# A change to a kernel

A Trainium2 kernel in Tile. Each change is traced through the code before it is run; then its result is given, and at the end why.

## The inputs

From the reference program:

~~~python
D_MODEL = 1024
BATCH = 1
SEQ = 256
DEPTH = 2
N_MIXERS = 2
PLE_DIM = 256
FFN_HIDDEN = ((8 * D_MODEL // 3 + 255) // 256) * 256
DA_HEADS = 8
DA_HEAD_DIM = D_MODEL // (2 * DA_HEADS)
Q_BLOCK = 128
NA_HEADS = 16
NA_HEAD_DIM = D_MODEL // NA_HEADS
GRID_W = 64
NA_KR = 8
NA_KC = 16
NORM_EPS = 1e-6
SUBLN_EPS = 1e-5
DEPTH_2 = 1
N_META = 16
D_MIX = D_MODEL
HEAD_DIM = 64
D_ATTN = D_MIX // 2
N_ATTN_HEADS = D_ATTN // HEAD_DIM
D_CONV = D_MIX - D_ATTN
N_CONV_GROUPS = D_CONV // HEAD_DIM
CONV_WIDTH = 3
D_FF = 4 * D_MODEL
EPS = 1e-5
NEG_INF = -1e30
D_IN_PROJ = 3 * D_ATTN + N_ATTN_HEADS + 3 * D_CONV
_drawn_inputs = setup_inputs
def setup_inputs(seed=0):
    out = dict(first_inputs(seed))
    for name, value in second_inputs(seed + 1).items():
        if name != "x":
            out[name + "_2"] = value
    return out
def setup_inputs(seed=0):
    import zlib
    import numpy as np
    out = dict(_drawn_inputs(seed))
    spreads = {}
    factors = {'norm_ple': 4.416,
     'da_lambda_k1': 8.0,
     'da_lambda_q2': 8.0,
     'out_norm_g_2': 3.834,
     'norm_mlp_g_2': 3.586,
     'final_norm_g_2': 2.697}
    for name, (base, spread) in spreads.items():
        noise = np.random.default_rng([zlib.crc32(name.encode()), seed]).standard_normal(out[name].shape)
        drawn = base * np.exp(spread * noise) if base else spread * noise
        out[name] = __import__('jax').numpy.asarray(drawn.astype(out[name].dtype))
    for name, factor in factors.items():
        out[name] = (out[name] * factor).astype(out[name].dtype)
    return out
~~~

## The kernel

This version passes the check below. Parts that the changes do not touch are left out, as marked.

~~~python
from contextlib import ExitStack
import concourse.bass as bass
import concourse.tile as tile
from concourse import mybir
from concourse._compat import with_exitstack
F32 = mybir.dt.float32
F32R = mybir.dt.float32r
AF = mybir.ActivationFunctionType
ALU = mybir.AluOpType
AX = mybir.AxisListType
PSUM = bass.MemoryType.PSUM
D = 1024
T = 256
NK = 8
FH = 2816
NFB = FH // 128
NMETA = 16
L2 = T + NMETA
NHALF = 313
RAWB = 8
HB = 6
LA = HB - 2
VEC = {}
def _vec_layout():
    o = 0
    for name, n in (
        ("nmix0", 8), ("nmix1", 8), ("nffn0", 8), ("nffn1", 8), ("nple0", 8), ("nple1", 8),
        ("nfin", 8), ("nmix2", 8), ("nmlp2", 8), ("nfin2", 8), ("subln", 1), ("bq", 8), ("bk", 8),
        ("ong", 8), ("cw", 12), ("bf", 1), ("lam", 4),
    ):
        VEC[name] = (o, n)
        o += n
    return o
NVEC = _vec_layout()
C_ID, C_DIST, C_MASK, C_IND, NCST = 0, 128, 640, 1184, 1186
class WeightStream:
    def __init__(self, nc, W, rawp, hp):
        self.nc, self.W, self.rawp, self.hp = nc, W, rawp, hp
        self.plan = []
        self.raw, self.parts = {}, {}
        self.ndma = self.nconv = 0
    def load_to(self, n):
        while self.ndma < min(n, NHALF):
            j = self.ndma
            t = self.rawp.tile([128, 1024], F32, tag="raw", name=f"raw{j}")
            self.nc.sync.dma_start(out=t, in_=self.W[j])
            self.raw[j] = t
            self.ndma += 1
    def conv_to(self, n):
        nc = self.nc
        while self.nconv < min(n, NHALF):
            j = self.nconv
            self.load_to(j + 1)
            raw = self.raw.pop(j)
            hi = self.hp.tile([128, 1024], F32R, tag="whi", name=f"whi{j}")
            lo = self.hp.tile([128, 1024], F32R, tag="wlo", name=f"wlo{j}")
            nc.scalar.copy(out=hi, in_=raw)
            nc.vector.tensor_tensor(out=lo, in0=raw, in1=hi.bitcast(F32), op=ALU.subtract)
            self.parts[j] = (hi, lo)
            self.nconv += 1
            self.load_to(self.nconv + RAWB)
    def take(self, src, n=1):
        i = len(self.plan)
        j, s = divmod(i, 8)
        assert s + n <= 8
        for q in range(n):
            name, layer, r, c = src
            self.plan.append((name, layer, r, c + 128 * q))
        self.conv_to(j + 1 + LA)
        for old in [q for q in self.parts if q < j]:
            del self.parts[old]
        hi, lo = self.parts[j]
        return hi[:, 128 * s:128 * (s + n)], lo[:, 128 * s:128 * (s + n)]
@with_exitstack
def tile_two_block_transformer(
    ctx: ExitStack,
    tc: tile.TileContext,
    W: bass.AP,
# ... lines 79 to 86 left out
):
    nc = tc.nc
    pe, act, dve, pool = nc.tensor, nc.scalar, nc.vector, nc.gpsimd
    rawp = ctx.enter_context(tc.tile_pool(name="rawp", bufs=RAWB))
    hp = ctx.enter_context(tc.tile_pool(name="hp", bufs=HB))
    cp = ctx.enter_context(tc.tile_pool(name="cp", bufs=1))
    xp = ctx.enter_context(tc.tile_pool(name="xp", bufs=2))
    tp = ctx.enter_context(tc.tile_pool(name="tp", bufs=3))
    mmp = ctx.enter_context(tc.tile_pool(name="mmp", bufs=5, space=PSUM))
    axp = ctx.enter_context(tc.tile_pool(name="axp", bufs=3, space=PSUM))
    ws = WeightStream(nc, W, rawp, hp)
    def mm_bank(name="mm"):
        return mmp.tile([128, 512], F32, tag="mm", name=name)
    def aux_bank(name="aux"):
        return axp.tile([128, 512], F32, tag="aux", name=name)
    def tmp(tag, n=T, dt=F32, bufs=None):
        return tp.tile([128, n], dt, tag=tag, name=tag, **({"bufs": bufs} if bufs else {}))
    ctx.enter_context(tc.manual_schedule())
    pin = cp.tile([128, 2, 2, T], F32, name="pin")
    nc.sync.dma_start(out=pin[:, 0], in_=pT[0])
    ws.load_to(2)
    vec = cp.tile([128, NVEC], F32, name="vec")
    nc.sync.dma_start(out=vec, in_=vecs)
    h = [cp.tile([128, T], F32, name=f"h{k}") for k in range(NK)]
    for k in range(NK):
        nc.sync.dma_start(out=h[k], in_=xT[k])
    cs = cp.tile([128, C_DIST], F32, name="cs")
    nc.sync.dma_start(out=cs, in_=cst[:, :C_DIST])
    ws.load_to(5)
    ind = cp.tile([128, 2], F32, name="ind")
    nc.sync.dma_start(out=ind, in_=cst[:, C_IND:C_IND + 2])
    nc.sync.dma_start(out=pin[:, 1], in_=pT[1])
    meta = cp.tile([128, NK, NMETA], F32, name="meta")
    nc.sync.dma_start(out=meta, in_=metaT)
    ws.load_to(RAWB)
    ident = cs[:, C_ID:C_ID + 128]
    ones = cp.tile([128, 128], F32, name="ones")
    dve.memset(ones, 1.0)
    onesn = cp.tile([128, 2], F32, name="onesn")
    dve.memset(onesn, 1.0 / D)
    mhalf = cp.tile([128, 8], F32, name="mhalf")
    pool.memset(mhalf, -0.5)
    def V(name, k=0):
        o, n = VEC[name]
        return vec[:, o + k:o + k + 1]
    def mm3(ps, w, x, start, stop):
        wh, wl = w
        xh, xl = x
        pe.matmul(out=ps, lhsT=wh, rhs=xh, start=start, stop=False)
        pe.matmul(out=ps, lhsT=wl, rhs=xh, start=False, stop=False)
        pe.matmul(out=ps, lhsT=wh, rhs=xl, start=False, stop=stop)
    def gemm_steps(nk, cols, src, rhs, evict, first=4, n=T):
        nm = len(cols)
        groups = [list(range(min(first, nm)))] + [[m] for m in range(first, nm)]
        for g in groups:
            banks = {m: mm_bank(f"mm{m}") for m in g}
            for k in range(nk):
                for m in g:
                    def step(k=k, m=m, banks=banks):
                        name, layer, c = src(cols[m])
                        mm3(banks[m][:, :n], ws.take((name, layer, 128 * k, c)), rhs(k),
                            k == 0, k == nk - 1)
                        if k == nk - 1:
                            evict(m, banks[m])
                    yield step
    def run(steps, hooks=None):
        for i, s in enumerate(steps):
            s()
            if hooks and i in hooks:
                hooks[i]()
    class Norm:
        def __init__(self, g, eps, last=False):
            self.g, self.eps = g, eps
            self.acc = tmp("acc", bufs=2)
            self.x = {}
            self.last = last
        def block(self, k):
            if not self.last:
                self.x[k] = split_scaled(h[k], V(self.g, k), f"x{k}")
            self.sumsq(k)
        def sumsq(self, k):
            if k == 0:
                act.activation(out=self.acc, in_=h[k], func=AF.Square)
            else:
                sq = tmp("sq", bufs=2)
                act.activation(out=sq, in_=h[k], func=AF.Square)
                dve.tensor_tensor(out=self.acc, in0=self.acc, in1=sq, op=ALU.add)
        def col(self):
            self.r = col_rstd(self.acc, self.eps)
            self.dg = diag(self.r)
        def bcast(self):
            ps = bcast_mm(self.dg)
            self.rb = cp.tile([128, T], F32, tag="rb", name="rb", bufs=2)
            act.copy(out=self.rb, in_=ps[:, :T])
            return ps
        def rhs(self, k):
            return self.x[k]
    def split_scaled(src, gcol, tag, n=T):
        xh = xp.tile([128, L2], F32R, tag=f"h{tag}", name=f"h{tag}")
        xl = xp.tile([128, L2], F32R, tag=f"l{tag}", name=f"l{tag}")
        split_into(xh[:, :n], xl[:, :n], src, gcol)
        return xh[:, :n], xl[:, :n]
    def split_into(xh, xl, src, gcol):
        act.activation(out=xh, in_=src, func=AF.Copy, scale=gcol)
        dve.scalar_tensor_tensor(out=xl, in0=src, scalar=gcol, in1=xh.bitcast(F32),
                                 op0=ALU.mult, op1=ALU.subtract)
    def col_ms(acc):
        ps = aux_bank("colps")
        for tb in range(2):
            pe.matmul(out=ps[:, 2 * tb:2 * tb + 2], lhsT=acc[:, 128 * tb:128 * tb + 128],
                      rhs=onesn, start=True, stop=True)
        return ps[:, 0:4:2]
    def rpow(m, n=2, tag="rc"):
        r = cp.tile([128, 8], F32, tag=tag, name=tag, bufs=4)
        pool.tensor_tensor(out=r[:, :n], in0=m[:, :n], in1=mhalf[:, :n], op=ALU.pow)
        return r
    def col_rstd(acc, eps):
        ms = col_ms(acc)
        m = cp.tile([128, 8], F32, tag="mc", name="mc", bufs=4)
        dve.tensor_scalar(out=m[:, :2], in0=ms, scalar1=eps, scalar2=None, op0=ALU.add)
        return rpow(m)
    def diag(r):
        dg = tmp("dg", bufs=2)
        for tb in range(2):
            dve.tensor_scalar(out=dg[:, 128 * tb:128 * tb + 128], in0=ident,
                              scalar1=r[:, tb:tb + 1], scalar2=None, op0=ALU.mult)
        return dg
    def bcast_mm(dg):
        ps = aux_bank("bps")
        for tb in range(2):
            s = slice(128 * tb, 128 * tb + 128)
            pe.matmul(out=ps[:, s], lhsT=ones, rhs=dg[:, s], start=True, stop=True)
        return ps
    def transpose(out, in_):
        k = in_.shape[0]
        pe.transpose(out=out, in_=in_, identity=ident[:k, :k])
    proj = [cp.tile([128, T], F32, name=f"proj{k}") for k in range(NK)]
    def ple_proj(i):
        ph = tp.tile([128, 2, T], F32R, tag="ph", name="ph", bufs=1)
        pl = tp.tile([128, 2, T], F32R, tag="pl", name="pl", bufs=1)
        act.copy(out=ph, in_=pin[:, i])
        dve.tensor_tensor(out=pl, in0=pin[:, i], in1=ph.bitcast(F32), op=ALU.subtract)
        def evict(m, ps):
            act.copy(out=proj[m], in_=ps[:, :T])
        run(gemm_steps(2, range(8), lambda c: ("ple_w_proj", i, 128 * c),
                       lambda k: (ph[:, k], pl[:, k]), evict, first=1))
    def ffn(i, nm, nxt):
        with ExitStack() as es:
            fp = es.enter_context(tc.tile_pool(name=f"ffn{i}", bufs=1))
# ... lines 236 to 238 left out
            def evict(m, ps):
                w, b = order[m]
                if w == "ffn_w_gate":
                    g1 = tmp("t1")
                    dve.tensor_tensor(out=g1, in0=ps[:, :T], in1=nm.rb, op=ALU.mult)
                    s = tmp("t2")
                    act.activation(out=s, in_=g1, func=AF.Silu)
                    st[b] = s
                else:
                    hd = tmp("t3")
                    dve.tensor_tensor(out=hd, in0=ps[:, :T], in1=st.pop(b), op=ALU.mult)
                    hh = fp.tile([128, T], F32R, name=f"hh{b}")
                    hl = fp.tile([128, T], F32R, name=f"hl{b}")
                    act.copy(out=hh, in_=hd)
                    dve.tensor_tensor(out=hl, in0=hd, in1=hh.bitcast(F32), op=ALU.subtract)
                    hid[b] = (hh, hl)
            run(gemm_steps(NK, order, lambda c: (c[0], i, 128 * c[1]), nm.rhs, evict),
                {9: nm.col, 19: nm.bcast})
            def evict2(m, ps):
                t = tmp("t1")
                dve.tensor_tensor(out=t, in0=ps[:, :T], in1=nm.rb, op=ALU.mult)
                dve.tensor_tensor(out=h[m], in0=h[m], in1=t, op=ALU.add)
                nxt.block(m)
            run(gemm_steps(NFB, range(NK), lambda c: ("ffn_w_down", i, 128 * c),
                           lambda k: hid[k], evict2))
    def ple(i, nm, nxt):
        def evict(m, ps):
            g1 = tmp("t1")
            dve.tensor_tensor(out=g1, in0=ps[:, :T], in1=nm.rb, op=ALU.mult)
            s = tmp("t2")
            act.activation(out=s, in_=g1, func=AF.Sigmoid)
            t = tmp("t3")
            dve.tensor_tensor(out=t, in0=s, in1=proj[m], op=ALU.mult)
            dve.tensor_tensor(out=h[m], in0=h[m], in1=t, op=ALU.add)
            nxt.block(m)
        run(gemm_steps(NK, range(NK), lambda c: ("ple_w_gate", i, 128 * c), nm.rhs, evict),
            {9: nm.col, 19: nm.bcast})
    def out_proj(name, layer, parts, nxt):
        def evict(m, ps):
            dve.tensor_tensor(out=h[m], in0=ps[:, :T], in1=h[m], op=ALU.add)
            nxt.block(m)
        return gemm_steps(NK, range(NK), lambda c: (name, layer, 128 * c),
                          lambda k: parts[k], evict)
    def take_n(it, n):
        for _ in range(n):
            s = next(it, None)
            if s is None:
                return
            s()
    def v_natural(name, nm, evict):
        banks = [[mm_bank(f"v{tb}{n}") for n in range(2)] for tb in range(2)]
        for k in range(NK):
            xh, xl = nm.rhs(k)
            for n in range(2):
                wh, wl = ws.take((name, 0, 128 * k, 2 * D + 512 * n), 4)
                for tb in range(2):
                    s = slice(128 * tb, 128 * tb + 128)
                    ps = banks[tb][n]
                    pe.matmul(out=ps, lhsT=xh[:, s], rhs=wh, start=(k == 0), stop=False)
                    pe.matmul(out=ps, lhsT=xh[:, s], rhs=wl, start=False, stop=False)
                    pe.matmul(out=ps, lhsT=xl[:, s], rhs=wh, start=False, stop=(k == NK - 1))
            if k == 2:
                nm.col()
# ... lines 302 to 306 left out
    def diff_attention(nm, nxt):
        with ExitStack() as es:
            ap = es.enter_context(tc.tile_pool(name="da", bufs=3))
            dist = ap.tile([128, 2, T], F32, name="dist", bufs=1)
# ... lines 311 to 313 left out
            lp = ap.tile([128, 2], F32, name="lp", bufs=1)
            dve.tensor_tensor(out=lp, in0=vec[:, o0:o0 + 2], in1=vec[:, o0 + 2:o0 + 4], op=ALU.mult)
            lps = aux_bank("lps")
            pe.matmul(out=lps[:, :2], lhsT=ones, rhs=lp, start=True, stop=True)
            le = ap.tile([128, 2], F32, name="le", bufs=1)
            act.activation(out=le, in_=lps[:, :2], func=AF.Exp)
            lam = ap.tile([128, 1], F32, name="lam", bufs=1)
            lam_init = 0.8 - 0.6 * 1.0
            dve.tensor_scalar(out=lam, in0=le[:, 0:1], scalar1=le[:, 1:2], scalar2=lam_init,
                              op0=ALU.subtract, op1=ALU.add)
            sub8 = ap.tile([128, 1], F32, name="sub8", bufs=1)
            dve.tensor_scalar(out=sub8, in0=V("subln"), scalar1=1.0 - lam_init, scalar2=None,
                              op0=ALU.mult)
            vt = [ap.tile([128, D], F32, name=f"v{tb}", bufs=1) for tb in range(2)]
            def evict_v(tb, n, ps):
                act.activation(out=vt[tb][:, 512 * n:512 * n + 512], in_=ps, func=AF.Copy,
                               scale=nm.r[:, tb:tb + 1])
            v_natural("da_w_qkv", nm, evict_v)
            rb8 = ap.tile([128, T], F32, name="rb8", bufs=1)
            act.mul(out=rb8, in_=nm.rb, mul=-0.125)
            S = {}
            def project(i):
                qt = ap.tile([128, T], F32, tag="q", name="q")
                kt = ap.tile([128, T], F32, tag="k", name="k")
                def evict(m, ps):
                    dve.tensor_tensor(out=(qt, kt)[m], in0=ps[:, :T], in1=(rb8, nm.rb)[m],
                                      op=ALU.mult)
                run(gemm_steps(NK, range(2), lambda c: ("da_w_qkv", 0, D * c + 128 * i), nm.rhs,
                               evict, first=1))
                S[i] = dict(q=qt, k=kt)
            def scores(i):
                s = S[i]
                bt = ap.tile([128, 2, T], F32, tag="bt", name="bt", bufs=2)
                act.mul(out=bt, in_=dist, mul=2.0 ** -(i + 1))
                mn = ap.tile([128, 4], F32, tag="mn", name="mn")
                sm = ap.tile([128, 4], F32, tag="sm", name="sm")
# ... lines 350 to 356 left out
                for qb in range(2):
                    e = ap.tile([128, 2, T], F32, tag="e", name="e", bufs=4)
# ... lines 359 to 368 left out
            def combine(i):
                s = S[i]
                rc = ap.tile([128, 4], F32, tag="rcp", name="rcp")
                dve.reciprocal(out=rc, in_=s["sm"])
                c1 = ap.tile([128, 2], F32, tag="c1", name="c1")
                dve.tensor_scalar(out=c1, in0=rc[:, 1:4:2], scalar1=lam, scalar2=None, op0=ALU.mult)
                s["a"] = []
                for qb in range(2):
                    e = s["e"][qb]
                    act.activation(out=e[:, 1], in_=e[:, 1], func=AF.Copy, scale=c1[:, qb:qb + 1])
                    a = ap.tile([128, T], F32, tag="a", name="a", bufs=4)
# ... lines 380 to 382 left out
            def trans(i):
                s = S[i]
                ps = aux_bank("T")
                for qb in range(2):
                    for kb in range(2):
                        transpose(ps[:, kb * T + 128 * qb:kb * T + 128 * qb + 128],
                                  s["a"][qb][:, 128 * kb:128 * kb + 128])
                aT = ap.tile([128, 2, T], F32, tag="aT", name="aT", bufs=2)
                act.copy(out=aT, in_=ps.rearrange("p (a b) -> p a b", a=2))
                s["aT"] = aT
            def av(i):
# ... lines 394 to 401 left out
                ss = ap.tile([128, 2], F32, tag="ss", name="ss")
# ... lines 403 to 407 left out
                m = ap.tile([128, 2], F32, tag="ms", name="ms")
# ... lines 409 to 411 left out
                on = ap.tile([128, T], F32, tag="on", name="on", bufs=2)
# ... lines 413 to 418 left out
            def outT_(i):
                s = S.pop(i)
                ps = aux_bank("oT")
                for qb in range(2):
                    sl = slice(128 * qb, 128 * qb + 128)
                    transpose(ps[:, sl], s["on"][:, sl])
                o[i] = split_scaled(ps[:, :T], sub8, f"x{i}")
            wo = out_proj("da_w_o", 0, o, nxt)
            H = 8
# ... lines 428 to 443 left out
    def nbr_attention(nm, nxt):
        with ExitStack() as es:
            ap = es.enter_context(tc.tile_pool(name="na", bufs=3))
            vt = [ap.tile([128, D], F32, name=f"v{tb}", bufs=1) for tb in range(2)]
            bv = ap.tile([128, D], F32, name="bv", bufs=1)
            nc.sync.dma_start(out=bv, in_=bvb)
            bias = {}
            def load_bias(hd):
                b = ap.tile([128, 2, T], F32, tag="nb", name="nb", bufs=4)
                nc.sync.dma_start(out=b, in_=nab[hd])
                bias[hd] = b
            for hd in range(2):
                load_bias(hd)
            bq8 = ap.tile([128, NK], F32, name="bq8", bufs=1)
# ... lines 458 to 460 left out
            def evict_v(tb, n, ps):
                sl = slice(512 * n, 512 * n + 512)
                dve.scalar_tensor_tensor(out=vt[tb][:, sl], in0=ps, scalar=nm.r[:, tb:tb + 1],
                                         in1=bv[:, sl], op0=ALU.mult, op1=ALU.add)
            v_natural("na_w_qkv", nm, evict_v)
            S = {}
            def project(j):
                qt = ap.tile([128, T], F32, tag="q", name="q")
                kt = ap.tile([128, T], F32, tag="k", name="k")
                def evict(m, ps):
                    t = tmp("t1")
                    dve.tensor_tensor(out=t, in0=ps[:, :T], in1=nm.rb, op=ALU.mult)
                    if m == 0:
                        act.activation(out=qt, in_=t, func=AF.Identity, scale=0.125,
                                       bias=bq8[:, j:j + 1])
                    else:
                        act.activation(out=kt, in_=t, func=AF.Identity, bias=V("bk", j))
# ... lines 478 to 483 left out
            def scores(j):
                s = S[j]
                mx = ap.tile([128, 4], F32, tag="mn", name="mx")
                nx = ap.tile([128, 4], F32, tag="nx", name="nx")
                sm = ap.tile([128, 4], F32, tag="sm", name="sm")
                rc = ap.tile([128, 4], F32, tag="rcp", name="rcp")
                for hh in range(2):
                    b = bias.pop(2 * j + hh)
                    ps = aux_bank("sc")
                    e = ap.tile([128, 2, T], F32, tag="e", name="e", bufs=4)
# ... lines 494 to 512 left out
            def combine(j):
                s = S[j]
                dve.reciprocal(out=s["rc"], in_=s["sm"])
                for hh in range(2):
                    e = s["e"][hh]
                    for qb in range(2):
                        c = 2 * hh + qb
                        dve.tensor_scalar(out=e[:, qb], in0=e[:, qb], scalar1=s["rc"][:, c:c + 1],
                                          scalar2=None, op0=ALU.mult)
            def trans(j):
                s = S[j]
                s["aT"] = {}
                for hh in range(2):
                    ps = aux_bank("T")
                    for qb in range(2):
                        for kb in range(2):
                            transpose(ps[:, kb * T + 128 * qb:kb * T + 128 * qb + 128],
                                      s["e"][hh][:, qb, 128 * kb:128 * kb + 128])
                    aT = ap.tile([128, 2, T], F32, tag="aT", name="aT", bufs=4)
                    act.copy(out=aT, in_=ps.rearrange("p (a b) -> p a b", a=2))
                    s["aT"][hh] = aT
            o = {}
            def av(j):
                s = S.pop(j)
                ps = aux_bank("av")
                for hh in range(2):
# ... lines 539 to 542 left out
                xh = xp.tile([128, L2], F32R, tag=f"hx{j}", name=f"hx{j}")
                xl = xp.tile([128, L2], F32R, tag=f"lx{j}", name=f"lx{j}")
                act.copy(out=xh[:, :T], in_=ps[:, :T])
                dve.tensor_tensor(out=xl[:, :T], in0=ps[:, :T], in1=xh[:, :T].bitcast(F32),
                                  op=ALU.subtract)
                o[j] = (xh[:, :T], xl[:, :T])
            wo = out_proj("na_w_o", 0, o, nxt)
            H = 8
            for i in range(H + 2):
                if i < H:
                    project(i)
                else:
                    take_n(wo, (12, 12)[i - H])
                if 0 <= i - 2 < H:
# ... lines 557 to 564 left out
    class Norm2(Norm):
        def __init__(self):
            super().__init__("nfin", 1e-6)
            self.acc2 = tmp("acc2", bufs=1)
            self.gg = cp.tile([128, NK], F32, name="gg")
            o1, o2 = VEC["nfin"][0], VEC["nmix2"][0]
            dve.tensor_tensor(out=self.gg, in0=vec[:, o1:o1 + NK], in1=vec[:, o2:o2 + NK],
                              op=ALU.mult)
            for k in range(NK):
                xh = xp.tile([128, L2], F32R, tag=f"hx{k}", name=f"hx{k}")
                xl = xp.tile([128, L2], F32R, tag=f"lx{k}", name=f"lx{k}")
                split_into(xh[:, :NMETA], xl[:, :NMETA], meta[:, k], V("nmix2", k))
                self.x[k] = (xh, xl)
            accm = tmp("accm", 128, bufs=1)
            dve.memset(accm, 0.0)
            mq = tmp("mq", 128, bufs=1)
            act.activation(out=mq, in_=meta.rearrange("p k t -> p (k t)"), func=AF.Square)
            dve.tensor_reduce(out=accm[:, :NMETA], in_=mq.rearrange("p (k t) -> p t k", k=NK),
                              axis=AX.X, op=ALU.add)
            ps = aux_bank("colm")
            pe.matmul(out=ps[:, :2], lhsT=accm, rhs=onesn, start=True, stop=True)
            m = cp.tile([128, 8], F32, tag="mc", name="mcm", bufs=4)
            dve.tensor_scalar(out=m[:, :1], in0=ps[:, 0:1], scalar1=1e-5, scalar2=None, op0=ALU.add)
            r = rpow(m, 1)
            dg = tmp("dg", bufs=2)
            dve.tensor_scalar(out=dg[:, :128], in0=ident, scalar1=r[:, 0:1], scalar2=None,
                              op0=ALU.mult)
            ps = aux_bank("bm")
            pe.matmul(out=ps[:, :128], lhsT=ones, rhs=dg[:, :128], start=True, stop=True)
            self.R = cp.tile([128, L2], F32, name="R")
            act.copy(out=self.R[:, :NMETA], in_=ps[:, :NMETA])
        def block(self, k):
            xh, xl = self.x[k]
            split_into(xh[:, NMETA:], xl[:, NMETA:], h[k], self.gg[:, k:k + 1])
            self.sumsq(k)
            sq = self.acc2 if k == 0 else tmp("sq", bufs=2)
            act.activation(out=sq, in_=h[k], func=AF.Square, scale=V("nfin", k))
            if k:
                dve.tensor_tensor(out=self.acc2, in0=self.acc2, in1=sq, op=ALU.add)
        def col(self):
            self.r = col_rstd(self.acc, self.eps)
            ms2 = col_ms(self.acc2)
            m = cp.tile([128, 8], F32, tag="mc", name="mc2", bufs=4)
            dve.tensor_tensor(out=m[:, :2], in0=ms2, in1=self.r[:, :2], op=ALU.mult)
            dve.tensor_tensor(out=m[:, :2], in0=m[:, :2], in1=self.r[:, :2], op=ALU.mult)
            dve.tensor_scalar(out=m[:, :2], in0=m[:, :2], scalar1=1e-5, scalar2=None, op0=ALU.add)
            r2 = rpow(m)
            dve.tensor_tensor(out=r2[:, :2], in0=r2[:, :2], in1=self.r[:, :2], op=ALU.mult)
            self.dg = diag(r2)
            self.dg1 = diag(self.r)
        def bcast(self):
            ps = bcast_mm(self.dg)
            act.copy(out=self.R[:, NMETA:], in_=ps[:, :T])
            ps = bcast_mm(self.dg1)
            self.rb = cp.tile([128, T], F32, tag="rb", name="rb1", bufs=2)
            act.copy(out=self.rb, in_=ps[:, :T])
    def mixer2(nm, nxt):
        with ExitStack() as es:
            ap = es.enter_context(tc.tile_pool(name="fa", bufs=2))
            mask = ap.tile([128, 2, L2], F32, name="mask", bufs=1)
            nc.sync.dma_start(out=mask, in_=cst[:, C_MASK:C_MASK + 2 * L2].rearrange(
                "p (a b) -> p a b", a=2))
            R8 = ap.tile([128, T], F32, name="R8", bufs=1)
            R2 = ap.tile([128, L2], F32, name="R2", bufs=1)
            cum = ap.tile([32, L2], F32, name="cum", bufs=1)
            cumq = ap.tile([128, 2, 8], F32, name="cumq", bufs=1)
            S = {j: {} for j in range(4)}
            o = {}
            QK = {"k": 512, "q": 0, "v": 1024, "f": 1536, "b": 1544, "c": 2056, "u": 2568}
            def after_bcast():
                nm.bcast()
                act.mul(out=R8, in_=nm.R[:, NMETA:], mul=-0.125)
                act.activation(out=R2, in_=nm.R, func=AF.Square)
            def gate(ps):
                def t(nm_):
                    return ap.tile([32, L2], F32, tag=nm_, name=nm_, bufs=1)
                z, e, w, w2, acc = t("fz"), t("fe"), t("fw"), t("fw2"), t("facc")
                dve.tensor_tensor(out=z, in0=ps[:32, :L2], in1=nm.R[:32], op=ALU.mult)
                dve.tensor_scalar(out=z, in0=z, scalar1=V("bf")[:32], scalar2=None, op0=ALU.add)
                dve.tensor_scalar(out=e, in0=z, scalar1=-1.0, scalar2=None, op0=ALU.mult)
                dve.tensor_tensor(out=e, in0=e, in1=z, op=ALU.min)
                act.activation(out=e, in_=e, func=AF.Exp)
                dve.tensor_scalar(out=w, in0=e, scalar1=2.0, scalar2=None, op0=ALU.add)
                dve.reciprocal(out=w, in_=w)
                dve.tensor_tensor(out=w, in0=w, in1=e, op=ALU.mult)
                dve.tensor_tensor(out=w2, in0=w, in1=w, op=ALU.mult)
                dve.tensor_scalar(out=acc, in0=w2, scalar1=1.0 / 15, scalar2=1.0 / 13,
                                  op0=ALU.mult, op1=ALU.add)
                for c in (11, 9, 7, 5, 3, 1):
                    dve.tensor_tensor(out=acc, in0=acc, in1=w2, op=ALU.mult)
                    dve.tensor_scalar(out=acc, in0=acc, scalar1=1.0 / c, scalar2=None, op0=ALU.add)
                dve.scalar_tensor_tensor(out=acc, in0=acc, scalar=2.0, in1=w, op0=ALU.mult,
                                         op1=ALU.mult)
                dve.scalar_tensor_tensor(out=acc, in0=z, scalar=0.0, in1=acc, op0=ALU.min,
                                         op1=ALU.subtract)
                dve.memset(w, 1.0)
                dve.tensor_tensor_scan(out=cum, data0=w, data1=acc, initial=0.0, op0=ALU.mult,
                                       op1=ALU.add)
            def cum_cols():
                ps = aux_bank("cq")
                for qb in range(2):
                    c0 = NMETA + 128 * qb
                    pe.transpose(out=ps[:, 32 * qb:32 * qb + 32], in_=cum[:, c0:c0 + 128],
                                 identity=ident[:32, :32])
                dve.tensor_copy(out=cumq, in_=ps[:, :64].rearrange("p (a b) -> p a b", a=2)[:, :, :8])
            def evict_qkv(what, j, ps):
# ... lines 671 to 673 left out
                elif what == "k":
                    s["k"] = ap.tile([128, L2], F32, tag="k", name="k")
                    dve.tensor_tensor(out=s["k"], in0=ps[:, :L2], in1=nm.R, op=ALU.mult)
                elif what == "q":
                    s["q"] = ap.tile([128, T], F32, tag="q", name="q")
                    dve.tensor_tensor(out=s["q"], in0=ps[:, NMETA:L2], in1=R8, op=ALU.mult)
                else:
                    s["vT"] = ap.tile([128, L2], F32, tag="vT", name="vT")
                    dve.tensor_tensor(out=s["vT"], in0=ps[:, :L2], in1=nm.R, op=ALU.mult)
            def rhs_all(k):
                xh, xl = nm.x[k]
                return xh, xl
            def src(c):
                what, j = c
                return ("w_in_2", 0, (QK[what] + 128 * j) if what != "f" else -1)
            def project(items, first, hooks=None):
                run(gemm_steps(NK, items, src, rhs_all,
                               lambda m, ps: evict_qkv(items[m][0], items[m][1], ps),
                               first=first, n=L2), hooks)
            def v_trans(j):
                s = S[j]
                ps = aux_bank("vt")
                for i, (a, b) in enumerate(((16, 144), (144, 272), (0, 16))):
                    pe.transpose(out=ps[:b - a, 128 * i:128 * i + 128], in_=s["vT"][:, a:b],
                                 identity=ident)
                v = ap.tile([128, 3, 128], F32, tag="v", name="v")
                act.copy(out=v[:, :2], in_=ps[:, :256].rearrange("p (a b) -> p a b", a=2))
                act.copy(out=v[:16, 2], in_=ps[:16, 256:384])
                s["v"] = v
            def scores(j):
                s = S[j]
                mn = ap.tile([128, 4], F32, tag="mn", name="mn")
                s["sm"] = ap.tile([128, 4], F32, tag="sm", name="sm")
                s["e"] = {}
                for hh in range(2):
# ... lines 709 to 720 left out
                    for qb in range(2):
# ... lines 722 to 724 left out
                        dk = ap.tile([128, L2], F32, tag="dk", name="dk", bufs=3)
# ... lines 726 to 728 left out
                        e = ap.tile([128, L2], F32, tag="e", name="e", bufs=6)
# ... lines 730 to 735 left out
            def trans(j):
# ... lines 737 to 739 left out
                for hh in range(2):
# ... lines 741 to 747 left out
                    aT = ap.tile([128, 384], F32, tag="aT", name="aT", bufs=3)
                    act.copy(out=aT, in_=ps[:, :384])
                    s["aT"][hh] = aT
                am = ap.tile([16, 512], F32, tag="am", name="am", bufs=1)
                act.copy(out=am, in_=pm[:16])
                s["am"] = am
            def av(j):
# ... lines 755 to 770 left out
                rs = ap.tile([128, 4, 1], F32, tag="rs", name="rs")
                dve.reciprocal(out=rs[:, :, 0], in_=s["sm"])
                on = ap.tile([128, 4, 64], F32, tag="on", name="on")
# ... lines 774 to 777 left out
                ss = ap.tile([128, 4], F32, tag="ss", name="ss")
# ... lines 779 to 782 left out
                r = ap.tile([128, 4, 1], F32, tag="rr", name="rr")
# ... lines 784 to 786 left out
            def out_trans(j):
                on = S[j]["on"].rearrange("p a b -> p (a b)")
                ps = aux_bank("oT")
                for qb in range(2):
                    sl = slice(128 * qb, 128 * qb + 128)
                    transpose(ps[:, sl], on[:, sl])
                o[j] = split_scaled(ps[:, :T], V("ong", j), f"x{j}")
            C = {}
            def evict_conv(what, j, ps):
                if what == "c":
                    C["cu"] = ap.tile([128, L2], F32, tag="cu", name="cu")
                    dve.tensor_tensor(out=C["cu"], in0=ps[:, :L2], in1=R2, op=ALU.mult)
                elif what == "u":
                    cu = C["cu"]
                    dve.tensor_tensor(out=cu, in0=ps[:, :L2], in1=cu, op=ALU.mult)
                    y = ap.tile([128, T], F32, tag="y", name="y")
                    act.activation(out=y, in_=cu[:, 14:14 + T], func=AF.Copy, scale=V("cw", j))
                    for kk in (1, 2):
                        dve.scalar_tensor_tensor(out=y, in0=cu[:, 14 + kk:14 + kk + T],
                                                 scalar=V("cw", 4 * kk + j), in1=y, op0=ALU.mult,
                                                 op1=ALU.add)
                    C["y"] = y
                else:
                    y = C["y"]
                    bR = tmp("t1")
                    dve.tensor_tensor(out=bR, in0=ps[:, NMETA:L2], in1=nm.R[:, NMETA:], op=ALU.mult)
                    dve.tensor_tensor(out=y, in0=y, in1=bR, op=ALU.mult)
                    sq = tmp("sq", bufs=2)
                    act.activation(out=sq, in_=y, func=AF.Square)
                    C[j] = (y, sq)
            def conv(j, mid=None):
                items = [("c", j), ("u", j), ("b", j)]
                run(gemm_steps(NK, items, src, rhs_all,
                               lambda m, ps: evict_conv(items[m][0], j, ps), first=1, n=L2), mid)
            def conv_norm(j):
                y, sq = C[j]
                ps = aux_bank("cg")
                for tb in range(2):
                    pe.matmul(out=ps[:, 2 * tb:2 * tb + 2], lhsT=sq[:, 128 * tb:128 * tb + 128],
                              rhs=ind, start=True, stop=True)
                m = ap.tile([128, 4], F32, tag="cm", name="cm")
                dve.tensor_scalar(out=m, in0=ps[:, :4], scalar1=1e-5, scalar2=None, op0=ALU.add)
                r = ap.tile([128, 4, 1], F32, tag="cr", name="cr")
                pool.tensor_tensor(out=r[:, :, 0], in0=m, in1=mhalf[:, :4], op=ALU.pow)
                re = ap.tile([128, 4, 64], F32, tag="cre", name="cre")
                dve.tensor_copy(out=re, in_=r.to_broadcast([128, 4, 64]))
                C["re", j] = re
            def conv_out(j):
                y, _ = C.pop(j)
                re = C.pop(("re", j)).rearrange("p a b -> p (a b)")
                ps = aux_bank("cT")
                for tb in range(2):
                    sl = slice(128 * tb, 128 * tb + 128)
                    transpose(ps[:, sl], re[:, sl])
                dve.tensor_tensor(out=y, in0=y, in1=ps[:, :T], op=ALU.mult)
                o[4 + j] = split_scaled(y, V("ong", 4 + j), f"x{4 + j}")
            project([("f", 0), ("k", 0), ("q", 0), ("v", 0)], 4, {9: nm.col, 21: after_bcast})
            for k in range(NK):
                dve.scalar_tensor_tensor(out=h[k], in0=h[k], scalar=V("nfin", k), in1=nm.rb,
                                         op0=ALU.mult, op1=ALU.mult)
            project([("k", 1), ("q", 1), ("v", 1)], 1, {7: lambda: v_trans(0)})
            cum_cols()
            scores(0)
            project([("k", 2), ("q", 2), ("v", 2)], 1, {7: lambda: v_trans(1)})
            trans(0)
            scores(1)
            av(0)
            project([("k", 3), ("q", 3), ("v", 3)], 1, {7: lambda: v_trans(2)})
            out_trans(0)
            trans(1)
            scores(2)
            av(1)
            conv(0, {7: lambda: v_trans(3)})
            out_trans(1)
            trans(2)
            scores(3)
            av(2)
            conv(1, {7: lambda: conv_norm(0), 15: lambda: conv_out(0)})
            out_trans(2)
            trans(3)
            conv(2, {1: lambda: av(3), 7: lambda: conv_norm(1), 11: lambda: out_trans(3),
                     15: lambda: conv_out(1)})
            conv(3, {7: lambda: conv_norm(2), 15: lambda: conv_out(2)})
            wo = out_proj("w_out_2", 0, o, nxt)
            take_n(wo, 6)
# ... lines 872 to 875 left out
    def ff2(nm, nxt):
        with ExitStack() as es:
            fp = es.enter_context(tc.tile_pool(name="ff", bufs=1))
            r2b = fp.tile([128, T], F32, name="r2b")
            hid = {}
            def bc():
                ps = nm.bcast()
                act.activation(out=r2b, in_=ps[:, :T], func=AF.Square)
            for half in range(2):
                def evict(m, ps):
                    rl = tmp("t2")
                    act.activation(out=rl, in_=ps[:, :T], func=AF.Relu)
                    sq = tmp("t1")
                    dve.tensor_tensor(out=sq, in0=rl, in1=rl, op=ALU.mult)
                    hh = fp.tile([128, T], F32R, tag=f"hh{m}", name=f"hh{m}")
                    hl = fp.tile([128, T], F32R, tag=f"hl{m}", name=f"hl{m}")
                    act.copy(out=hh, in_=sq)
                    dve.tensor_tensor(out=hl, in0=sq, in1=hh.bitcast(F32), op=ALU.subtract)
                    hid[m] = (hh, hl)
                run(gemm_steps(NK, range(16), lambda c: ("w_ff1_2", 0, 2048 * half + 128 * c),
                               nm.rhs, evict), None if half else {9: nm.col, 19: bc})
                def evict2(m, ps):
                    t = tmp("t1")
                    dve.tensor_tensor(out=t, in0=ps[:, :T], in1=r2b, op=ALU.mult)
                    dve.tensor_tensor(out=h[m], in0=h[m], in1=t, op=ALU.add)
                    if half:
                        nxt.block(m)
                run(gemm_steps2(16, half, hid, evict2))
    def gemm_steps2(nk, half, hid, evict):
        groups = [list(range(4))] + [[m] for m in range(4, NK)]
        for g in groups:
            banks = {m: mm_bank(f"mm{m}") for m in g}
            for k in range(nk):
                for m in g:
                    def step(k=k, m=m, banks=banks):
                        mm3(banks[m][:, :T], ws.take(("w_ff2_2", 0, 2048 * half + 128 * k, 128 * m)),
                            hid[k], k == 0, k == nk - 1)
                        if k == nk - 1:
                            evict(m, banks[m])
                    yield step
    ple_proj(0)
    n = Norm("nmix0", 1e-6)
    for k in range(NK):
        n.block(k)
    nf = Norm("nffn0", 1e-6)
    diff_attention(n, nf)
    npl = Norm("nple0", 1e-6)
    ffn(0, nf, npl)
    n = Norm("nmix1", 1e-6)
    ple(0, npl, n)
    nf = Norm("nffn1", 1e-6)
    nbr_attention(n, nf)
    npl = Norm("nple1", 1e-6)
    ffn(1, nf, npl)
    ple_proj(1)
    n2 = Norm2()
    ple(1, npl, n2)
    nm = Norm("nmlp2", 1e-5)
    mixer2(n2, nm)
    fin = Norm("nfin2", 1e-5, last=True)
    ff2(nm, fin)
    fin.col()
    fin.bcast()
    for k in range(NK):
        y = tmp("t1")
        dve.scalar_tensor_tensor(out=y, in0=h[k], scalar=V("nfin2", k), in1=fin.rb, op0=ALU.mult,
                                 op1=ALU.mult)
        nc.sync.dma_start(out=outT[k], in_=y)
    assert len(ws.plan) == 8 * NHALF, len(ws.plan)
    return ws.plan
def _consts(np):
    c = np.zeros((128, NCST), np.float32)
# ... lines 948 to 950 left out
    for qb in range(2):
        c[:, C_DIST + T * qb:C_DIST + T * qb + T] = np.abs(128 * qb + p - kk)
        key = np.arange(L2)[None, :]
        c[:, C_MASK + L2 * qb:C_MASK + L2 * qb + L2] = np.where(
            key <= NMETA + 128 * qb + p, 0.0, 1e30)
    c[:64, C_IND] = 1.0 / 64
    c[64:, C_IND + 1] = 1.0 / 64
    return c
def _layout(inp, np):
    f = {k: np.asarray(v) for k, v in inp.items()}
    def cols(a):
        return a.reshape(-1, 128).T
    vec = np.zeros((128, NVEC), np.float32)
    def put(name, a):
        o, n = VEC[name]
        vec[:a.shape[0], o:o + n] = a
# ... lines 967 to 993 left out
    p = f["p"][:, 0].transpose(0, 2, 1).reshape(2, 2, 128, T).transpose(0, 2, 1, 3)
    meta = f["meta_tokens_2"].T.reshape(NK, 128, NMETA).transpose(1, 0, 2)
    bvb = np.broadcast_to(f["na_b_qkv"][0, 2 * D:][None], (128, D))
    return dict(xT=x, pT=p, metaT=meta, vecs=vec, bvb=bvb, nab=nab, cst=_consts(np))
def _weights(inp, plan, np):
    f = {}
    out = np.zeros((NHALF, 128, 1024), np.float32)
    for i, (name, layer, r, c) in enumerate(plan):
        if name not in f:
# ... lines 1003 to 1005 left out
        if c < 0:
            out[j, :, 128 * s:128 * s + 8] = w[r:r + 128, 1536:1544]
        else:
            out[j, :, 128 * s:128 * s + 128] = w[r:r + 128, c:c + 128]
    return out
def kernel(**inputs):
# ... lines 1012 to 1014 left out
    lay = {k: np.ascontiguousarray(v) for k, v in _layout(inputs, np).items()}
    nc = bacc.Bacc("TRN2", target_bir_lowering=False, num_devices=1)
    shapes = [("W", (NHALF, 128, 1024))] + [(k, v.shape) for k, v in lay.items()]
    args = [nc.dram_tensor(f"in_{k}", s, F32, kind="ExternalInput").ap() for k, s in shapes]
    args.append(nc.dram_tensor("out_0", (NK, 128, T), F32, kind="ExternalOutput").ap())
# ... lines 1020 to 1027 left out
~~~

## The check

Each version is built for the chip and then run in the instruction-level simulator with its race detector on. The run must end, and the outputs must be finite and agree with the reference within bounds. A version can fail by a data race, a semaphore race, a deadlock, NaN or inf, wrong values, a read of memory that it has not written, or a refusal by the build. The simulator fills memory that was never written with NaN and refuses most reads of bytes that still belong to an earlier tile. Tile gives a tile its slot at its first write; tiles of one tag take their slots in the order in which the code first writes them, while other ready work may be reordered; a deadlock over slots is found when the kernel is built.

## Change 1, to the kernel above

~~~diff
--- before.py
+++ after.py
@@ -18,7 +18,7 @@
 L2 = T + NMETA
 NHALF = 313
 RAWB = 8
-HB = 6
+HB = 5
 LA = HB - 2
 VEC = {}
 def _vec_layout():
@@ -38,7 +38,8 @@
         self.nc, self.W, self.rawp, self.hp = nc, W, rawp, hp
         self.plan = []
         self.raw, self.parts = {}, {}
-        self.ndma = self.nconv = 0
+        self.ndma = self.nconv = self.nhi = 0
+        self.later = []
     def load_to(self, n):
         while self.ndma < min(n, NHALF):
             j = self.ndma
@@ -48,17 +49,29 @@
             self.ndma += 1
     def conv_to(self, n):
         nc = self.nc
-        while self.nconv < min(n, NHALF):
-            j = self.nconv
-            self.load_to(j + 1)
+        for j in range(self.nconv, min(n, NHALF)):
+            self.hi_to(j + 2)
             raw = self.raw.pop(j)
-            hi = self.hp.tile([128, 1024], F32R, tag="whi", name=f"whi{j}")
+            hi = self.parts[j]
             lo = self.hp.tile([128, 1024], F32R, tag="wlo", name=f"wlo{j}")
-            nc.scalar.copy(out=hi, in_=raw)
             nc.vector.tensor_tensor(out=lo, in0=raw, in1=hi.bitcast(F32), op=ALU.subtract)
             self.parts[j] = (hi, lo)
             self.nconv += 1
             self.load_to(self.nconv + RAWB)
+    def hi_to(self, n):
+        for j in range(self.nhi, min(n, NHALF)):
+            self.load_to(j + 1)
+            hi = self.hp.tile([128, 1024], F32R, tag="whi", name=f"whi{j}", bufs=HB + 1)
+            self.nc.scalar.copy(out=hi, in_=self.raw[j])
+            self.parts[j] = hi
+            self.nhi += 1
+    def defer(self, fn):
+        while len(self.later) > 3:
+            self.later.pop(0)()
+        self.later.append(fn)
+    def flush(self):
+        while self.later:
+            self.later.pop(0)()
     def take(self, src, n=1):
         i = len(self.plan)
         j, s = divmod(i, 8)
@@ -66,7 +79,9 @@
         for q in range(n):
             name, layer, r, c = src
             self.plan.append((name, layer, r, c + 128 * q))
-        self.conv_to(j + 1 + LA)
+        if s == 0:
+            self.conv_to(j + 1 + LA)
+            self.flush()
         for old in [q for q in self.parts if q < j]:
             del self.parts[old]
         hi, lo = self.parts[j]
@@ -162,7 +177,7 @@
             self.last = last
         def block(self, k):
             if not self.last:
-                self.x[k] = split_scaled(h[k], V(self.g, k), f"x{k}")
+                self.x[k] = split_scaled(h[k], V(self.g, k), f"x{k}", later=True)
             self.sumsq(k)
         def sumsq(self, k):
             if k == 0:
@@ -170,8 +185,10 @@
             else:
                 sq = tmp("sq", bufs=2)
                 act.activation(out=sq, in_=h[k], func=AF.Square)
-                dve.tensor_tensor(out=self.acc, in0=self.acc, in1=sq, op=ALU.add)
+                ws.defer(lambda: dve.tensor_tensor(
+                    out=self.acc, in0=self.acc, in1=sq, op=ALU.add))
         def col(self):
+            ws.flush()
             self.r = col_rstd(self.acc, self.eps)
             self.dg = diag(self.r)
         def bcast(self):
@@ -181,15 +198,20 @@
             return ps
         def rhs(self, k):
             return self.x[k]
-    def split_scaled(src, gcol, tag, n=T):
+    def split_scaled(src, gcol, tag, n=T, later=False):
         xh = xp.tile([128, L2], F32R, tag=f"h{tag}", name=f"h{tag}")
         xl = xp.tile([128, L2], F32R, tag=f"l{tag}", name=f"l{tag}")
-        split_into(xh[:, :n], xl[:, :n], src, gcol)
+        split_into(xh[:, :n], xl[:, :n], src, gcol, later)
         return xh[:, :n], xl[:, :n]
-    def split_into(xh, xl, src, gcol):
+    def split_into(xh, xl, src, gcol, later=False):
         act.activation(out=xh, in_=src, func=AF.Copy, scale=gcol)
-        dve.scalar_tensor_tensor(out=xl, in0=src, scalar=gcol, in1=xh.bitcast(F32),
-                                 op0=ALU.mult, op1=ALU.subtract)
+        def lo():
+            dve.scalar_tensor_tensor(out=xl, in0=src, scalar=gcol, in1=xh.bitcast(F32),
+                                     op0=ALU.mult, op1=ALU.subtract)
+        if later:
+            ws.defer(lo)
+        else:
+            lo()
     def col_ms(acc):
         ps = aux_bank("colps")
         for tb in range(2):
@@ -250,7 +272,8 @@
                     hh = fp.tile([128, T], F32R, name=f"hh{b}")
                     hl = fp.tile([128, T], F32R, name=f"hl{b}")
                     act.copy(out=hh, in_=hd)
-                    dve.tensor_tensor(out=hl, in0=hd, in1=hh.bitcast(F32), op=ALU.subtract)
+                    ws.defer(lambda: dve.tensor_tensor(
+                        out=hl, in0=hd, in1=hh.bitcast(F32), op=ALU.subtract))
                     hid[b] = (hh, hl)
             run(gemm_steps(NK, order, lambda c: (c[0], i, 128 * c[1]), nm.rhs, evict),
                 {9: nm.col, 19: nm.bcast})
@@ -595,13 +618,15 @@
             act.copy(out=self.R[:, :NMETA], in_=ps[:, :NMETA])
         def block(self, k):
             xh, xl = self.x[k]
-            split_into(xh[:, NMETA:], xl[:, NMETA:], h[k], self.gg[:, k:k + 1])
+            split_into(xh[:, NMETA:], xl[:, NMETA:], h[k], self.gg[:, k:k + 1], later=True)
             self.sumsq(k)
             sq = self.acc2 if k == 0 else tmp("sq", bufs=2)
             act.activation(out=sq, in_=h[k], func=AF.Square, scale=V("nfin", k))
             if k:
-                dve.tensor_tensor(out=self.acc2, in0=self.acc2, in1=sq, op=ALU.add)
+                ws.defer(lambda: dve.tensor_tensor(
+                    out=self.acc2, in0=self.acc2, in1=sq, op=ALU.add))
         def col(self):
+            ws.flush()
             self.r = col_rstd(self.acc, self.eps)
             ms2 = col_ms(self.acc2)
             m = cp.tile([128, 8], F32, tag="mc", name="mc2", bufs=4)
@@ -890,7 +915,8 @@
                     hh = fp.tile([128, T], F32R, tag=f"hh{m}", name=f"hh{m}")
                     hl = fp.tile([128, T], F32R, tag=f"hl{m}", name=f"hl{m}")
                     act.copy(out=hh, in_=sq)
-                    dve.tensor_tensor(out=hl, in0=sq, in1=hh.bitcast(F32), op=ALU.subtract)
+                    ws.defer(lambda: dve.tensor_tensor(
+                        out=hl, in0=sq, in1=hh.bitcast(F32), op=ALU.subtract))
                     hid[m] = (hh, hl)
                 run(gemm_steps(NK, range(16), lambda c: ("w_ff1_2", 0, 2048 * half + 128 * c),
                                nm.rhs, evict), None if half else {9: nm.col, 19: bc})
@@ -917,6 +943,7 @@
     n = Norm("nmix0", 1e-6)
     for k in range(NK):
         n.block(k)
+        ws.flush()
     nf = Norm("nffn0", 1e-6)
     diff_attention(n, nf)
     npl = Norm("nple0", 1e-6)
@@ -934,6 +961,7 @@
     mixer2(n2, nm)
     fin = Norm("nfin2", 1e-5, last=True)
     ff2(nm, fin)
+    ws.flush()
     fin.col()
     fin.bcast()
     for k in range(NK):
~~~

### Trace

1. The hunks in order.
- `HB = 5`, so `LA = 3`. Tag "wlo" has 5 slots.
- `conv_to` is split. `hi_to` makes "whi" with `bufs=HB + 1` = 6 slots, one tile ahead. "raw" keeps 8.
- New `later` list with `defer` (pops while more than 3 are held, then appends) and `flush`.
- `take`: `conv_to` and `flush` run only at `s == 0`.
- `Norm.block`, `sumsq` and `col`: the low half and the `acc` add are deferred. `col` flushes.
- `split_scaled` and `split_into` gain `later`.
- `ffn` evict defers the write of `hl`, which reads `hd` (tag "t3", 3 slots).
- `Norm2.block` defers the low half and both adds. Its two squares per block use tag "sq", 2 slots.
- `ff2` evict defers `hl`, which reads `sq` from `tmp("t1")`, 3 slots.
- Main body: a flush after each first `n.block(k)` and one before `fin.col()`.

2. Weight stream, first trip. `load_to(RAWB)` has issued raw0 to raw7. `take` at i=0 calls `conv_to(4)`. For j=0, `hi_to(2)` writes whi0 and whi1, then lo0 is made, `raw.pop(0)` has happened, and `load_to(9)` asks for raw8 in raw0's slot. Both readers of raw0 (the ScalarE copy and the subtract) are already written. At the end of the call lo0 to lo3 and whi0 to whi4 exist.
Middle trip, half j: lo(j+3) needs the slot of lo(j-2), and whi(j+4) needs that of whi(j-2). All matmuls of half j-2 are already written. Last trip: `min(n, NHALF)` bounds both loops, and whi312 exists when j=312 is converted. `raw[j]` in `hi_to` is read before its pop, since the pop for j follows `hi_to(j + 2)`. The stream closes.

3. Can a half be entered without `s == 0`? `assert s + n <= 8` forbids crossing a half, so index 8j is always the start of a take. `parts[j]` is a pair by then, because `conv_to(j + 4)` covers j. The loop that deletes older keys leaves the lone future `hi` alone. Closed.

4. Do the lambdas bind the right tiles? `sq` is local to each call of `sumsq` or `Norm2.block`. `hd`, `hh` and `hl` are local to each `evict`. `xl`, `src` and `gcol` are parameters of one `split_into` call. No loop variable is captured, so late binding does no harm.

5. Is a low half used before its deferred writer? Take the last block of a gemm, m=7, with its `lo` in the list. In the next gemm, `mm3(banks[m][:, :n], ws.take(...), rhs(k), ...)` evaluates `take` first, and the next half's first take flushes. Counts: `ple_proj` 16, `v_natural` 8 per k, `project` 16, `out_proj` 64, `ffn` up side 44·8 = 352 (the `order` list is left out, but two kinds over `NFB` = 22 blocks give 44), down 22·8 = 176, mixer2 projections 32 and 24, conv 24 each. All are multiples of 8, so gemms begin at s=0 and flush. `col` flushes as well. This ordering holds.

6. How long can an entry wait in a group of four? Group one of a gemm with nk=8 takes 32 weights, and m=0..3 evict at relative takes 28, 29, 30, 31, which are s = 4, 5, 6, 7. The previous flush is at take 24. No flush falls between these four evictions, so only the depth limit in `defer` releases entries.

7. Plain `Norm` in such a group, from an empty list:
- block0: [lo0].
- block1: square sq1, then [lo0, lo1, a1].
- block2: [lo0, lo1, a1, lo2], square sq2, then a2 pops lo0.
- block3: lo3 pops lo1; square sq3 is written while a1, the reader of sq1, has not been written.

"sq" has two slots, so sq3 on ScalarE needs sq1's slot. `defer` of a3 then pops a1. On VectorE nothing ahead of a1 depends on sq3, so ScalarE waits for a later-written but reachable add. With per-engine order this can still advance.

8. `Norm2.block` in `ple(1, ...)`, with two squares per block. After block1: [lo0, lo1, a1, b1]. Block2: lo2 pops lo0; square a2 needs the slot behind a1; its defer pops lo1; square b2 needs the slot behind b1; its defer pops a1. The list is [b1, lo2, a2, b2]. Next is the eviction of m=3: VectorE g1, ScalarE Sigmoid into `s`, VectorE `t = s * proj[m]`, VectorE h add, and only then does `nxt.block(3)` pop b1.
In written order ScalarE holds b2 before the Sigmoid, and b2 waits for the b1 add. VectorE holds `t` before the b1 add, and `t` waits for the Sigmoid. That is a cycle: b2 → b1 add → t → Sigmoid → b2. The Trainium skill states that ScalarE and VectorE queues are strict FIFO, so neither engine can step over its blocked head.

9. Can the scheduler lift the b1 add over `t`? The body enters `tc.manual_schedule()`, which points to the written order being kept; its internals are not printed. If ready work could be moved ahead, this cycle would open. This is the one doubt.

10. `ff2`, first group, is a second case. mixer2 takes 32+72+96+64 = 264, a multiple of 8, so evictions are again at s = 4 to 7. The evict runs `sq = tmp("t1")`, the VectorE multiply into it, the ScalarE copy, then `ws.defer` of `hl`. After m=0, 1, 2 the list holds hl0, hl1, hl2; `len(self.later) > 3` is false, so none is popped. m=3 asks for a fourth "t1" tile with 3 slots. Its first write, on VectorE, needs sq0 released; sq0's reader hl0 is written only at the next flush, later on the same VectorE. VectorE waits for its own later instruction. Hooks 9 and 19 lie before step 28 and give no flush in between. This needs no second engine.

11. `ffn` evict with "t3": the first group of four contains up to four evictions, and the `order` line is left out. If gate and up alternate, two `hd` tiles are live against three slots. Later groups are eight takes each with a flush at their start, so no shortage follows from the printed lines.

12. SBUF: one "wlo" tile fewer (4 KiB per partition less) and six "whi" as before, so space shrinks. New operands are the same instructions as before, in SBUF, on ScalarE and VectorE.

13. Weighing: the stream, the closures and the read-before-write order hold. The deferred readers outlive their tags' slots. The first true cycle is in `ple(1)` with "sq", and `ff2` with "t1" blocks VectorE on itself. Both are slot cycles which the build finds, provided the written order is kept. The forecast is a deadlock.

Verdict before the run: it deadlocks (chance of passing: 6 in 100).

### Result

The version deadlocked.

~~~text
DeadlockException: Deadlock detected!
Tile raw223_8679 (needed by I-8680, InstDMACopy from kernel.py::47) is waiting for a slot of tag 'raw' of pool 'rawp' (bufs=8); all of that tag's slots are held by raw215_8281, raw216_8313, raw217_8357, raw218_8397, raw219_8491, raw220_8521, raw221_8561, raw222_8596.
Tile sq_8653 (needed by I-8654, InstActivation from kernel.py::624) is waiting for a slot of tag 'sq' (without tag= or offset=, a tile's tag is its name) of pool 'tp' (bufs=2); all of that tag's slots are held by sq_8636, sq_8650.
If the tiles on a line above must be live at the same time, raise bufs= for their tag or give some of them another tag.
  line 1048, in kernel: with tile.TileContext(nc) as tc:
~~~

## Trying a fix

Step 8 found it: sq_8653 is b2, the square at line 624; sq_8636 is b1 and sq_8650 a2, filling both "sq" slots. The add freeing b1 stays deferred past the Sigmoid. The raw223_8679 line is likely secondary. Step 10's "t1" needs the same shorter list.

~~~diff
--- before.py
+++ after.py
@@ -67,5 +67,5 @@
             self.nhi += 1
     def defer(self, fn):
-        while len(self.later) > 3:
+        while len(self.later) > 1:
             self.later.pop(0)()
         self.later.append(fn)
~~~

At most two entries stay deferred. In `Norm2`, `lo2` releases a1 and the next defer releases b1, before b2 is written. In `ff2`, hl0 is written at m=2, before the fourth "t1" tile. Plain `Norm`, `fin` and "t3" fit likewise. No tile grows, and the flushes before gemms remain. The residual risk is a fault in left-out lines or one that the deadlock hid; the weight stream's counts look sound. Chance of passing: 88 in 100.

The patched version passed the check.

The run confirms that the patched version builds and agrees with the reference; it was not run on a chip. The patch cures the fault. It gives up depth: four deferred entries become at most two, also for plain `Norm`, whose adds needed no cut. "Likewise" is false for `fin`: its third "sq" tile is written before a1, which the next defer pops. It still advances, because nothing ahead of a1 on VectorE waits for that square. "t1" in `ff2` was not tested alone.

## Why change 1 failed

The rule comes from the code and the message: a slot is freed only after all readers of its tile, and `tc.manual_schedule()` appears to keep the written order. A deferred reader must therefore not stand behind work that waits for the slot which it frees.

Before the change each add was written directly after its square, and the subtract in `ff2` directly after its copy, so no tile waited for a reader still held in `later`.

On a chip. The build stops while the instructions are being ordered, so no program exists and nothing reaches a chip.

The trace in hindsight. The forecast was right. Step 8 decided it: its list and its cycle agree with the message's holders.

Step 9's doubt is settled: the build did not lift the b1 add over `t`. Step 10's "t1" fault in `ff2` was not reached by the failing run. By the code it stands: with three entries held, `len(self.later) > 3` never pops hl0 before the fourth tile. The patched version does not have it, since the third `defer` issues hl0. Step 11 left `order` open, as its line is not printed; with at most two entries held, the three "t3" slots suffice whatever that order is.

To carry over. When a change defers instructions that read rotating tiles, count how many tiles of each tag the deferral list can keep unread against that tag's `bufs`. Then check whether the pop that frees a slot is written behind work that waits for that slot.
